# A change to a kernel

A Trainium2 kernel in Tile. Each change is traced through the code before it is run; then its result is given, and at the end why.

## The inputs

From the reference program:

~~~python
D_MODEL = 1024
BATCH = 1
SEQ = 512
DEPTH = 2
GRID_W = 64
CTX_LEN = 256
HEAD_DIM = 64
N_Q_HEADS = 8
N_KV_HEADS = 2
Q_PER_KV = N_Q_HEADS // N_KV_HEADS
ATTN_WIDTH = N_Q_HEADS * HEAD_DIM
KV_WIDTH = N_KV_HEADS * HEAD_DIM
WINDOW = 128
BLOCK = 128
ROPE_BASE = 10000.0
POOL_WINDOWS = (2, 4, 8, 16)
POOL_GROUP = 64
POOL_WIDTH = POOL_GROUP * len(POOL_WINDOWS)
CONV_WIDTH = 256
CONV_K = 31
N_BRANCH = 3
SPLIT_POOL = POOL_WIDTH
SPLIT_Q = SPLIT_POOL + ATTN_WIDTH
SPLIT_K = SPLIT_Q + KV_WIDTH
SPLIT_V = SPLIT_K + KV_WIDTH
SPLIT_CONV = SPLIT_V + 2 * CONV_WIDTH
IN_WIDTH = SPLIT_CONV + N_BRANCH * D_MODEL
D_FF = 4 * D_MODEL
ALPHA = (2 * DEPTH) ** 0.25
BETA = (8 * DEPTH) ** -0.25
LN_EPS = 1e-5
NEG = -1e30
kernel_name = "hybrid_pool_swa_conformer_deepnorm_dit"
_drawn_inputs = setup_inputs
def setup_inputs(seed: int = 0) -> dict:
    key = jax.random.key(seed)
    ks = jax.random.split(key, 32)
    f = jnp.float32
    D = D_MODEL
    def nrm(k, shape, s):
        return jax.random.normal(k, shape, f) * s
    return {
        "x": nrm(ks[0], (BATCH, SEQ, D), 1.0),
        "c": nrm(ks[1], (BATCH, D), 1.0),
        "ctx": nrm(ks[2], (BATCH, CTX_LEN, D), 1.0),
        "c_ctx": nrm(ks[3], (D,), 1.0),
        "w_mod": nrm(ks[4], (DEPTH, D, 6 * D), 0.5 * D ** -0.5),
        "b_mod": nrm(ks[5], (DEPTH, 6 * D), 0.02),
        "w_in": nrm(ks[6], (DEPTH, D, IN_WIDTH), D ** -0.5),
        "b_in": nrm(ks[7], (DEPTH, IN_WIDTH), 0.02),
        "pool_w": nrm(ks[8], (DEPTH, len(POOL_WINDOWS), POOL_GROUP, POOL_GROUP), POOL_GROUP ** -0.5),
        "pool_scale": 1.0 + nrm(ks[9], (DEPTH, POOL_WIDTH), 0.02),
        "w_pool_out": nrm(ks[10], (DEPTH, POOL_WIDTH, D), POOL_WIDTH ** -0.5),
        "attn_sink": nrm(ks[11], (DEPTH, N_Q_HEADS), 0.5),
        "w_attn_out": nrm(ks[12], (DEPTH, ATTN_WIDTH, D), ATTN_WIDTH ** -0.5),
        "conv_w": nrm(ks[13], (DEPTH, CONV_K, CONV_WIDTH), CONV_K ** -0.5),
        "conv_b": nrm(ks[14], (DEPTH, CONV_WIDTH), 0.02),
        "conv_ln_g": 1.0 + nrm(ks[15], (DEPTH, CONV_WIDTH), 0.02),
        "conv_ln_b": nrm(ks[16], (DEPTH, CONV_WIDTH), 0.02),
        "w_conv_out": nrm(ks[17], (DEPTH, CONV_WIDTH, D), CONV_WIDTH ** -0.5),
        "w_out": nrm(ks[18], (DEPTH, D, D), BETA * D ** -0.5),
        "ln1_g": 1.0 + nrm(ks[19], (DEPTH, D), 0.02),
        "ln1_b": nrm(ks[20], (DEPTH, D), 0.02),
        "w_mlp1": nrm(ks[21], (DEPTH, D, D_FF), D ** -0.5),
        "b_mlp1": nrm(ks[22], (DEPTH, D_FF), 0.02),
        "w_mlp2": nrm(ks[23], (DEPTH, D_FF, D), BETA * D_FF ** -0.5),
        "b_mlp2": nrm(ks[24], (DEPTH, D), 0.02),
        "ln2_g": 1.0 + nrm(ks[25], (DEPTH, D), 0.02),
        "ln2_b": nrm(ks[26], (DEPTH, D), 0.02),
    }
def setup_inputs(seed=0):
    import zlib
    import numpy as np
    out = dict(_drawn_inputs(seed))
    spreads = {}
    factors = {'ctx': 8.0,
     'c_ctx': 4.197,
     'b_mod': 3.352,
     'b_in': 8.0,
     'pool_scale': 8.0,
     'attn_sink': 8.0,
     'w_attn_out': 2.76,
     'conv_b': 8.0,
     'conv_ln_g': 8.0,
     'conv_ln_b': 8.0,
     'b_mlp1': 8.0,
     'b_mlp2': 8.0}
    for name, (base, spread) in spreads.items():
        noise = np.random.default_rng([zlib.crc32(name.encode()), seed]).standard_normal(out[name].shape)
        drawn = base * np.exp(spread * noise) if base else spread * noise
        out[name] = __import__('jax').numpy.asarray(drawn.astype(out[name].dtype))
    for name, factor in factors.items():
        out[name] = (out[name] * factor).astype(out[name].dtype)
    return out
~~~

## The kernel

This version passes the check below. Parts that the changes do not touch are left out, as marked.

~~~python
import heapq
from contextlib import ExitStack
import numpy as np
import concourse.bass as bass
import concourse.tile as tile
from concourse import mybir
from concourse._compat import with_exitstack
F32 = mybir.dt.float32
F32R = mybir.dt.float32r
AF = mybir.ActivationFunctionType
ALU = mybir.AluOpType
AX = mybir.AxisListType
PSUM = bass.MemoryType.PSUM
DRAM = bass.MemoryType.DRAM
P = 128
D = 1024
KD = D // P
TL, TC = 512, 256
TA = TL + TC
DEPTH = 2
NH, NKV, HD = 8, 2, 64
SCALE = HD ** -0.5
ALPHA = (2 * DEPTH) ** 0.25
EPS = 1e-5
NEG = -1e30
CK = 31
HALO = CK // 2
PADP = 8
RW = TL + 2 * PADP
RB = 5
NIN = 36
NF = 32
GRP = 4
NGRP = NF // GRP
NRING = 7
W_S = 3500
W_S3 = 12000
W_PT = 5000
W_CN = 10000
W_PV = 1800
NEXTRA = (4, 6)
W_CHAIN = ((51000, 33000, 45000, 45000, 45000, 45000),
           (30000, 42000, 30000, 30000),
           (35000, 35000, 35000, 35000, 80000, 60000))
ON_I0 = "G"
ON_I1 = "GV"
W_MOD = 13000
NST = 3
XTB = 6
WMB = 10
E_A = 100
E_B = 30
W_PP = 2800
W_PC = 0
MODV = (0, 2)
POST = 3
TAIL = 0
TAIL3 = 3
ON_L = "GV"
ON_C = "G"
MODVC = ()
W_VAL = 9000
EV_MOD = 3500
W_CONV0 = 145000
W_CONV1 = 118000
T_POOL, T_Q, T_K, T_V, T_A, T_B, T_G = 0, 2, 6, 7, 8, 10, 12
T_PRE = (T_A, T_B, T_A + 1, T_B + 1, T_POOL)
POOL_W = (2, 4, 8, 16)
SHUF = [(i + 16) % 32 for i in range(32)]
@with_exitstack
def backbone(ctx: ExitStack, tc: tile.TileContext, I: dict, out: bass.AP):
    nc = tc.nc
    V, S, G, T = nc.vector, nc.scalar, nc.gpsimd, nc.tensor
    cst = ctx.enter_context(tc.tile_pool(name="cst", bufs=1))
    ab = ctx.enter_context(tc.tile_pool(name="ab", bufs=1))
    dram = ctx.enter_context(tc.tile_pool(name="dram", bufs=1, space=DRAM))
    psa = ctx.enter_context(tc.tile_pool(name="psa", bufs=2, space=PSUM))
    cnt = {"n": 0}
    def uid(s):
        cnt["n"] += 1
        return f"{s}_{cnt['n']}"
    def bank(pool=None):
        return (pool or psa).tile([P, 512], F32, tag="ps", name=uid("ps"))
    def load(pool, ap, tag, **kw):
        t = pool.tile(list(ap.shape), F32, tag=tag, name=uid(tag), **kw)
        nc.sync.dma_start(out=t, in_=ap)
        return t
    ident = load(cst, I["ident"], "ident")
    idr = cst.tile([P, P], F32R, tag="idr", name="idr")
    V.tensor_copy(idr, ident)
    mhalf = cst.tile([P, 8], F32, tag="mhalf", name="mhalf")
    V.memset(mhalf, -0.5)
    unit = cst.tile([P, 2, 32], F32, tag="unit", name="unit")
# ... lines 94 to 96 left out
    sc = cst.tile([P, KD, 32], F32, tag="sc", name="sc")
    AB = [
        [ab.tile([P, KD, TA], F32R, tag=f"{n}{h}", name=f"act{n}{h}") for h in "hl"]
        for n in "ab"
    ]
    wp = ctx.enter_context(tc.tile_pool(name="wp", bufs=NRING))
    ring = {"n": 0, "lo": 0, "extra": None, "size": NRING, "on": "GGV", "early": 0}
    def raw():
        return wp.tile([P, 512], F32, tag="raw", name=uid("raw"), bufs=5)
    def weight_unit(ap):
        with tc.high_priority(ring["early"]):
            return weight_parts(ap)
    def weight_parts(ap):
        r = raw()
        nc.sync.dma_start(out=r, in_=ap)
        pool = wp if ring["n"] % ring["size"] < NRING else ring["extra"]
        ring["n"] += 1
        wh = pool.tile([P, 512], F32R, tag="wh", name=uid("wh"))
        wl = pool.tile([P, 512], F32R, tag="wl", name=uid("wl"))
        S.copy(wh, r)
        ring["lo"] += 1
        e = V if ring["on"][ring["lo"] % len(ring["on"])] == "V" else G
        e.tensor_tensor(out=wl, in0=r, in1=wh[:].bitcast(F32), op=ALU.subtract)
        return wh, wl
    def weight_a(ap):
        u = [weight_unit(ap[:, c:c + 512]) for c in range(0, ap.shape[1], 512)]
        def at(hl, k):
            return u[k // 4][hl][:, (k % 4) * P:(k % 4 + 1) * P]
        return at
    def mm_a_steps(w, x, ks, outs, w0=0, start=True, stop=True):
        for ps, sl in outs:
            for n, k in enumerate(ks):
                first, last = n == 0, n == len(ks) - 1
                for hl, xi in ((0, 0), (0, 1), (1, 0)):
                    T.matmul(ps, w(hl, w0 + n), x[xi][:, k, sl],
                             start=(start and first and hl == 0 and xi == 0),
                             stop=(stop and last and hl == 1))
                yield 3 * (sl.stop - sl.start)
    def mm_b_steps(ps, x, k0, n, tsl, w, cs=slice(0, 512)):
        for k in range(n):
            wh, wl = w[k][0][:, cs], w[k][1][:, cs]
            T.matmul(ps, x[0][:, k0 + k, tsl], wh, start=(k == 0), stop=False)
            T.matmul(ps, x[0][:, k0 + k, tsl], wl, start=False, stop=False)
            T.matmul(ps, x[1][:, k0 + k, tsl], wh, start=False, stop=(k == n - 1))
            yield 3 * (cs.stop - cs.start)
    modT = {}
    grow = {}
    def mod_steps(i, s, c0, n, chunk, psum=None, ps=None, row=None):
        q = n // 4
        ps = bank(psum) if ps is None else ps
        for k in range(KD):
            for j in range(4):
                if j == 0 or (j * q) % w.shape[-1] == 0:
                    w = chunk()
                    c = c0 + j * q
                    nc.sync.dma_start(out=w, in_=I["wmod"][i, s, k, :, c:c + w.shape[-1]])
                o = (j * q) % w.shape[-1]
                T.matmul(ps[32 * j:32 * j + 32, :q], sc[:, k, :], w[:, o:o + q],
                         start=(k == 0), stop=(k == KD - 1))
                if w.shape[-1] == q and j < 3:
                    yield
            yield
        mod_finish(i, s, c0, n, ps, row)
        yield
    def mod_sums_steps(i, s, chunk, psum):
        rows = 2 if i == 0 or s < 2 else 1
        acc = [chunk() for _ in range(rows)]
        for k in range(KD):
            w = chunk()
            nc.sync.dma_start(out=w, in_=I["wmod"][i, s, k])
            for r in range(rows):
                for h in range(2):
                    o, x = (t[:, h * 512:(h + 1) * 512] for t in (acc[r], w))
                    if k == 0:
                        V.tensor_scalar(out=o, in0=x, scalar1=sc[:, k, r:r + 1], scalar2=None, op0=ALU.mult)
                    else:
                        V.scalar_tensor_tensor(out=o, in0=x, scalar=sc[:, k, r:r + 1], in1=o,
                                               op0=ALU.mult, op1=ALU.add)
            yield
        ps = bank(psum)
        for r in range(rows):
            for j in range(4):
                T.matmul(ps[32 * j:32 * j + 32, :256], unit[:, r, :], acc[r][:, j * 256:(j + 1) * 256],
                         start=(r == 0), stop=(r == rows - 1))
        yield
        mod_finish(i, s, 0, D, ps, None)
        yield
    def mod_finish(i, s, c0, n, ps, row):
        q = n // 4
        if row is None:
            row = cst.tile([P, 256], F32, tag="row", name=uid("row"))
            nc.sync.dma_start(out=row, in_=I["bmod"][i, s])
        V.tensor_add(row, ps[:, :q], row)
        if s in (2, 5):
            V.tensor_scalar(out=row, in0=row, scalar1=(0.5 if s == 2 else 1.0) / ALPHA, scalar2=None,
                            op0=ALU.mult)
            d = dram.tile([2, D], F32, tag=f"g{i}{s}", name=uid("gd"))
            for j in range(4):
                nc.sync.dma_start(out=d[:, j * q:(j + 1) * q], in_=row[32 * j:32 * j + 2, :])
            grow[i, s] = d
        else:
# ... lines 198 to 200 left out
            if (i, s) not in modT:
                modT[i, s] = cst.tile([P, 2, KD], F32, tag=f"mT{i % 2}{s}", name=uid("mT"))
# ... lines 203 to 208 left out
    LS, CS = slice(0, TL), slice(TL, TA)
    def split(hi, lo, src, eh, el):
        if eh is S:
            S.copy(hi, src)
        else:
            eh.tensor_copy(hi, src)
        el.tensor_tensor(out=lo, in0=src, in1=hi.bitcast(F32), op=ALU.subtract)
    def stats(pool, n):
        return pool.tile([P, n, 6], F32, tag=f"st{n}", name=uid("st"), bufs=8 if n < 4 else 1)
    def ln_finish(pool, st, eps=EPS):
        mv = pool.tile([P, 2], F32, tag="mv", name=uid("mv"), bufs=6)
        V.bn_aggr(mv, st)
        rs = pool.tile([P, 3], F32, tag="rs", name=uid("rs"), bufs=6)
        V.tensor_scalar(out=rs[:, 0:1], in0=mv[:, 1:2], scalar1=eps, scalar2=None, op0=ALU.add)
        G.tensor_tensor(out=rs[:, 1:2], in0=rs[:, 0:1], in1=mhalf[:, 0:1], op=ALU.pow)
        V.scalar_tensor_tensor(out=rs[:, 2:3], in0=mv[:, 0:1], scalar=-1.0, in1=rs[:, 1:2],
                               op0=ALU.mult, op1=ALU.mult)
        return mv[:, 0:1], rs[:, 1:2], rs[:, 2:3]
    def ln_stats(pool, xt):
        st = stats(pool, 2)
        for h in range(2):
            V.bn_stats(st[:, h, :], xt[:, h * 512:(h + 1) * 512])
        return ln_finish(pool, st)
    def normalise(h, xt, nt, ln):
        mu, rs, nmr = ln
        if h == 0:
            V.tensor_scalar(out=nt, in0=xt, scalar1=mu, scalar2=rs, op0=ALU.subtract, op1=ALU.mult)
        else:
            S.activation(nt, xt, AF.Identity, bias=nmr, scale=rs)
    def modulate(pool, h, nt, i, s, st, dst, tt, onv):
        sh, scl = modT[i, s][:, st, :], modT[i, s + 1][:, st, :]
        ps = bank()
        for k in range(4):
            T.transpose(ps[:, k * P:(k + 1) * P], nt[:, k * P:(k + 1) * P], ident)
        hf = pool.tile([P, 4, P], F32, tag="hf", name=uid("hf"), bufs=2)
        for k in range(4):
# ... lines 245 to 249 left out
            else:
                S.activation(hf[:, k, :], src, AF.Identity, bias=sh[:, kk:kk + 1],
                             scale=scl[:, kk:kk + 1])
        sl = (slice(None), slice(4 * h, 4 * h + 4), slice(tt * P, (tt + 1) * P))
        split(dst[0][sl], dst[1][sl], hf[:, :, :], S, G)
    def glu(pool, scratch, j, ps_a, ps_b, b_in, st):
        n = TL if st == 0 else TC
        sg = scratch("sgb")
        S.activation(sg[:, :n], ps_b, AF.Sigmoid, bias=b_in[:, T_B + j:T_B + j + 1])
        gl = pool.tile([P, n + 2 * HALO], F32, tag=f"gl{st}", name=uid("gl"), bufs=2)
        G.memset(gl[:, 0:HALO], 0.0)
        G.memset(gl[:, HALO + n:], 0.0)
        mid = gl[:, HALO:HALO + n]
        S.activation(mid, ps_a, AF.Identity, bias=b_in[:, T_A + j:T_A + j + 1])
        G.tensor_tensor(out=mid, in0=mid, in1=sg[:, :n], op=ALU.mult)
        return gl
    def conv(pool, psum, cvec, gls, st):
        n = TL if st == 0 else TC
        ps = psum.tile([P, 1024], F32, tag="S", name=uid("cp"))
        accs = []
        for j in range(2):
            gl, run = gls[j, st], ps[:, j * 512:j * 512 + n]
            acc = pool.tile([P, n], F32, tag=f"ca{st}", name=uid("ca"), bufs=2)
            V.tensor_scalar(out=run, in0=gl[:, 0:n], scalar1=cvec[:, j, 0:1], scalar2=cvec[:, j, 31:32],
                            op0=ALU.mult, op1=ALU.add)
            for k in range(1, CK):
                V.scalar_tensor_tensor(out=run if k < CK - 1 else acc, in0=gl[:, k:k + n],
                                       scalar=cvec[:, j, k:k + 1], in1=run, op0=ALU.mult, op1=ALU.add)
            accs.append(acc)
        return accs
    def conv_norm(pool, scratch, cvec, accs, st, dst):
        n = TL if st == 0 else TC
        base = 0 if st == 0 else TL
        for b0 in range(0, n, 256):
            pt, pb = bank(), bank()
            for q in range(2):
                for j in range(2):
# ... lines 287 to 289 left out
            for q in range(2):
                x = pt[:, q * 256:(q + 1) * 256]
                sb = stats(pool, 1)
                V.bn_stats(sb[:, 0, :], x)
                mu, rs, _ = ln_finish(pool, sb)
                V.tensor_scalar(out=nt[:, q * 256:(q + 1) * 256], in0=x, scalar1=mu, scalar2=rs,
# ... lines 296 to 301 left out
            for j in range(2):
                g, b = cvec[:, j, 32:33], cvec[:, j, 33:34]
                y = scratch("cy")[:, :256]
                V.tensor_scalar(out=y, in0=pb[:, j * 256:(j + 1) * 256], scalar1=g, scalar2=b,
                                op0=ALU.mult, op1=ALU.add)
                sg = scratch("cs")[:, :256]
                S.activation(sg, y, AF.Sigmoid)
                V.tensor_mul(y, y, sg)
                sl = (slice(None), 2 + j, slice(base + b0, base + b0 + 256))
                split(dst[0][sl], dst[1][sl], y[:, :], V, G)
            yield 2000
    def pool_branch(scratch, j, ps, b_in, inv, st, dst):
# ... lines 314 to 339 left out
        for h in range(2):
            lvl = 2 * j + 1 + h
            r = slice(64 * h, 64 * h + 64)
            t = s[lvl]
            V.scalar_tensor_tensor(out=d[r, :], in0=t[r, PADP:PADP + n], scalar=1.0 / (1 << lvl),
                                   in1=up[r, PADP:PADP + n], op0=ALU.mult, op1=ALU.subtract)
            for e, c in ((0, 0), (1, n - 8)):
                V.tensor_mul(d[r, c:c + 8], t[r, PADP + c:PADP + c + 8], inv[r, j, e * 8:e * 8 + 8])
                V.tensor_sub(d[r, c:c + 8], d[r, c:c + 8], up[r, PADP + c:PADP + c + 8])
        sl = (slice(None), 4 + j, slice(base, base + n))
        split(dst[0][sl], dst[1][sl], d[:, :], V, G)
    def rope(sh, qf, cs):
        V.stream_shuffle(out=sh, in_=qf[:, LS], mask=SHUF)
        G.tensor_tensor(out=sh, in0=sh, in1=cs[:, 1, :], op=ALU.mult)
        V.tensor_mul(qf[:, LS], qf[:, LS], cs[:, 0, :])
        V.tensor_add(qf[:, LS], qf[:, LS], sh)
    def softmax_pv(pp, pss, g, Pt, vtiles, negm, sums, V_, sink, dst, qsl):
        es = pp.tile([P, 4], F32, tag="es", name=uid("es"), bufs=2)
# ... lines 358 to 368 left out
        def transposes(ns):
            big = pss.tile([P, 1024], F32, tag="S", name=uid("pt"))
            for n in ns:
                pt = big[:, (n % 2) * 512:(n % 2 + 1) * 512]
                for a in range(4):
                    T.transpose(pt[:, a * P:(a + 1) * P], Pt[a][:, n * P:(n + 1) * P], ident)
                pts.append(pt)
# ... lines 376 to 378 left out
        for n0 in range(0, nt, 2):
# ... lines 380 to 382 left out
            for n in ns:
                ph = pp.tile([P, 512], F32R, tag="pth", name=uid("pth"), bufs=2)
                pl = pp.tile([P, 512], F32R, tag="ptl", name=uid("ptl"), bufs=2)
# ... lines 386 to 394 left out
        t1 = pp.tile([P, 512], F32R, tag="pth", name=uid("pth"), bufs=2)[0:64, :].bitcast(F32)
        t1 = t1.rearrange("p (a q) -> p a q", a=4)
        S.copy(t1, po[64:128, :].rearrange("p (a q) -> p a q", a=4))
        ot = pp.tile([P, 2, P], F32, tag="ot", name=uid("ot"), bufs=1)
# ... lines 399 to 401 left out
        sl = (slice(None), slice(4 + 2 * g, 6 + 2 * g), qsl)
        split(dst[0][sl], dst[1][sl], ot[:, :, :], V, G)
    def attn_ctx(pp, pss, g, nb, Q, KH, KL, V_, nsink, sink, dst):
        qsl = slice(TL + nb * P, TL + (nb + 1) * P)
        s = pss.tile([P, 1024], F32, tag="S", name=uid("S"))
# ... lines 407 to 410 left out
        negm = pp.tile([P, 4], F32, tag="ngm", name=uid("ngm"), bufs=3)
        mx = pp.tile([P, 4], F32, tag="mx", name=uid("mx"), bufs=3)
        V.tensor_reduce(out=mx, in_=s.rearrange("p (a k) -> p a k", a=4), axis=AX.X, op=ALU.max)
        V.scalar_tensor_tensor(out=negm, in0=mx, scalar=-SCALE, in1=nsink[:, 4 * g:4 * g + 4],
                               op0=ALU.mult, op1=ALU.min)
        sums = pp.tile([P, 4], F32, tag="sums", name=uid("sums"), bufs=3)
        Pt = []
        for a in range(4):
            p = pp.tile([P, 640], F32, tag="P", name=uid("P"), bufs=8)
# ... lines 420 to 424 left out
    def attn_lat(pp, pss, g, n, Q, KH, KL, V_, nsink, sink, dst, masks):
# ... lines 426 to 430 left out
        negm = pp.tile([P, 4], F32, tag="ngm", name=uid("ngm"), bufs=3)
        mx = pp.tile([P, 4], F32, tag="mx", name=uid("mx"), bufs=3)
        sums = pp.tile([P, 4], F32, tag="sums", name=uid("sums"), bufs=3)
        Pt = []
        for a in range(4):
            s = pss.tile([P, 1024], F32, tag="S", name=uid("S"))
# ... lines 437 to 451 left out
            p = pp.tile([P, 640], F32, tag="P", name=uid("P"), bufs=8)
# ... lines 453 to 460 left out
    def tick(cols):
        pe["t"] += cols
        while pe["due"] and pe["due"][0][0] <= pe["t"]:
            drain(heapq.heappop(pe["due"])[2])
        if pe["pace"] is not None and pe["t"] >= pe["next"]:
            pe["next"] = pe["t"] + pe["every"]
            next(pe["pace"], None)
    def drain(steps):
        for cols in steps:
            tick(cols)
    def later(cols, steps):
        pe["n"] += 1
        heapq.heappush(pe["due"], (pe["t"] + cols, pe["n"], steps))
    def flush():
        while pe["due"]:
            drain(heapq.heappop(pe["due"])[2])
    def ready(left):
        while len(pe["due"]) > left:
            drain(heapq.heappop(pe["due"])[2])
    def pace(steps, every, start=0):
        pe["pace"], pe["every"], pe["next"] = steps, every, pe["t"] + start
    consts = {}
    def fetch(i):
        consts[i] = [load(cst, I[n] if n == "inv" else I[n][i], n)
                     for n in ("b_in", "cvec", "inv", "psc", "sink")]
    def w_phase(i, A, B, has_ctx, pre, todo):
        outs_all = [(0, LS), (1, CS)] if has_ctx else [(0, LS)]
        LC = [sl for _, sl in outs_all]
        W = TA if has_ctx else TL
        with ExitStack() as ph:
            sm = ph.enter_context(tc.tile_pool(name=f"smW{i}", bufs=1, reuse_waits="tile"))
# ... lines 492 to 494 left out
            nsink = sm.tile([P, NH], F32, tag="nsink", name=uid("nsink"))
            V.tensor_scalar(out=nsink, in0=sink, scalar1=-1.0, scalar2=None, op0=ALU.mult)
            bg = sm.tile([P, 3 * KD], F32, tag="bg", name=uid("bg"))
            V.tensor_scalar(out=bg, in0=b_in[:, T_G:], scalar1=0.5, scalar2=None, op0=ALU.mult)
            mg = ph.enter_context(tc.tile_pool(name=f"mg{i}", bufs=4 if todo else 6, reuse_waits="tile"))
            sgd = [dram.tile([P, W], F32, tag=f"sg{i}{m}", name=uid("sgd")) for m in range(KD)]
            mfd = [dram.tile([P, W], F32, tag=f"mf{i}{m}", name=uid("mfd")) for m in range(KD)]
            mix = ph.enter_context(ExitStack())
            kv = mix.enter_context(tc.tile_pool(name=f"kv{i}", bufs=1, reuse_waits="tile"))
            t12 = mix.enter_context(ExitStack())
            cp = t12.enter_context(tc.tile_pool(name=f"cp{i}", bufs=1, side="right", reuse_waits="tile"))
            def scratch(name):
                return cp.tile([P, RW], F32, tag="t", name=uid(name), bufs=RB)
# ... lines 508 to 512 left out
            psg = ph.enter_context(tc.tile_pool(name=f"psg{i}", bufs=2, space=PSUM, reuse_waits="tile"))
            pss = mix.enter_context(tc.tile_pool(name=f"pss{i}", bufs=2, space=PSUM, reuse_waits="tile"))
            if todo:
                pace((x for s in todo[:1] for x in mod_steps(i, s, 0, D, lambda: mg.tile(
                    [P, W], F32, tag="sg", name=uid("wm"))[:, :512])), 10000, 20000)
            def proj(t, sls):
                w = weight_a(I["win"][i, t])
                o = [(bank(psg)[:, :sl.stop - sl.start], sl) for sl in sls]
                drain(mm_a_steps(w, A, range(KD), o))
                return [x[0] for x in o]
            pend = []
            def gate_steps(m, b, w2=None, ks=(), done=None):
                t = KD * b + m
                w = weight_a(I["win"][i, T_G + t])
                g = mg.tile([P, W], F32, tag="sg", name=uid("sg"))
# ... lines 528 to 536 left out
                return g
            def piece(w, ks, w0, g, o, done):
                while ks[0] not in mixed:
                    yield None
                yield from branch_steps(w, ks, w0, g, [o], psg)
                if done:
                    done(g)
            def branch_steps(w, ks, w0, g, outs, pool):
                for _, sl in outs:
                    ps = bank(pool)[:, :sl.stop - sl.start]
                    yield from mm_a_steps(w, B, ks, [(ps, sl)], w0)
                    V.scalar_tensor_tensor(out=g[:, sl], in0=g[:, sl], scalar=1.0, in1=ps,
                                           op0=ALU.add, op1=ALU.mult)
# ... lines 550 to 554 left out
                def merge(m, e):
                    G.tensor_tensor(out=d[m], in0=d[m], in1=e, op=ALU.add)
                    nc.sync.dma_start(out=mfd[m], in_=d.pop(m))
# ... lines 558 to 565 left out
            def weight_half(m):
                w = weight_unit(I["wbr"][i, m][:, 0:4 * P])
                return lambda hl, k: w[hl][:, k * P:(k + 1) * P]
            mixed = set()
            other = gated_steps()
            def cover(cols):
                while cols > 0:
                    c = next(other, None)
                    if c is None:
                        return
                    tick(c)
                    cols -= c
            cs = load(kv, I["cs"], "cs")
            masks = kv.tile([P, 2, P], F32R, tag="masks", name=uid("masks"))
            KH = [kv.tile([P, TA], F32R, tag=f"kh{g}", name=uid("kh")) for g in range(NKV)]
            KL = [kv.tile([P, TA], F32R, tag=f"kl{g}", name=uid("kl")) for g in range(NKV)]
            V_ = kv.tile([P, 6, NKV, P], F32R, tag="V", name=uid("V"))
            def evac(ps, t):
                qf = kv.tile([P, TA], F32, tag="qf", name=uid("qf"))
                for st, p_ in enumerate(ps):
                    sl = (LS, CS)[st]
                    S.activation(qf[:, sl], p_, AF.Identity, bias=b_in[:, t:t + 1])
                return qf
            def query(Q, g, jj, temp):
                t = T_Q + 2 * g + jj
                qf = evac(proj(t, LC), t)
                rope(temp, qf, cs)
                for par in range(2):
                    r = slice(64 * par, 64 * par + 64)
                    ro = slice(64 - 64 * par, 128 - 64 * par)
                    q = Q[2 * jj + par]
                    S.copy(q[r, :W], qf[r, :W])
                    V.tensor_tensor(out=q[ro, :W], in0=qf[r, :W], in1=q[r, :W].bitcast(F32),
                                    op=ALU.subtract)
# ... lines 600 to 610 left out
            def values():
                pt = pss.tile([P, 1024], F32, tag="S", name=uid("vt"))
                for t in range(6):
                    T.transpose(pt[:, t * P:(t + 1) * P], vf[:, t * P:(t + 1) * P], ident)
                src = pt[:, :6 * P].rearrange("p (t g d) -> p t g d", t=6, g=NKV)
                for g in range(NKV):
                    for t in (slice(0, 4), slice(4, 6)):
                        vh, vl = (V_[:, t, g, c:c + 64] for c in (0, 64))
                        S.copy(vh, src[:, t, g, :])
                        V.tensor_tensor(out=vl, in0=src[:, t, g, :], in1=vh.bitcast(F32), op=ALU.subtract)
                yield 0
# ... lines 622 to 631 left out
            Q = [kv.tile([P, W], F32R, tag=f"q{a}", name=uid("q")) for a in range(4)]
# ... lines 633 to 637 left out
            def pool_products():
                for j in range(2):
                    pw = scratch("pw")[:, :P]
                    nc.sync.dma_start(out=pw, in_=I["poolw"][i, j])
                    pwh = cp.tile([P, P], F32R, tag="pwh", name=uid("pwh"))
                    pwl = cp.tile([P, P], F32R, tag="pwl", name=uid("pwl"))
# ... lines 644 to 656 left out
            accs = {st: conv(cp, pss, cvec, gls, st) for st, _ in outs_all}
            cover((W_CONV0 if has_ctx else W_CONV1) - W_PC)
            for wait in pool_products():
                cover(wait)
# ... lines 661 to 668 left out
            pp = mix.enter_context(tc.tile_pool(name=f"pp{i}", bufs=1, side="right", reuse_waits="tile"))
            if todo:
                for _ in pe["pace"]:
                    pass
                pace((x for s in todo[1:] for x in mod_steps(i, s, 0, D, lambda: pp.tile(
                    [P, 256], F32, tag="wm", name=uid("wm"), bufs=3))), EV_MOD)
            def items():
                for g in range(NKV):
                    if g:
                        Q[:] = [kv.tile([P, W], F32R, tag=f"q{a}", name=uid("q")) for a in range(4)]
                        for jj in range(2):
                            query(Q, g, jj, pp.tile([P, TL], F32, tag="rt", name=uid("rt"), bufs=1))
                    for n in range(4):
                        yield attn_lat(pp, pss, g, n, Q, KH, KL, V_, nsink, sink, B, masks)
                        if has_ctx and n % 2:
                            yield attn_ctx(pp, pss, g, n // 2, Q, KH, KL, V_, nsink, sink, B)
            queue, flight = items(), {"n": 0, "scores": False, "busy": False, "products": None, "held": []}
            def launch():
                while flight["n"] < 2 and not flight["scores"] and not flight["busy"]:
                    flight["busy"] = True
                    x = next(queue, None)
                    flight["busy"] = False
                    if x is None:
                        return
                    flight["n"] += 1
                    flight["scores"] = True
                    later(0, block_steps(x))
            def block_steps(x):
                r = next(x, 0)
                if r is None:
                    flight["scores"] = False
                    later(0, block_steps(x))
                    launch()
# ... lines 702 to 707 left out
                elif r[0] == "products":
                    if flight["products"]:
                        flight["held"].append(resume(x))
                    else:
                        yield from resume(x)
# ... lines 713 to 715 left out
            def resume(x):
                flight["products"] = x
                yield from block_steps(x)
            launch()
            while pe["due"]:
                c = next(other, None)
                if c is None:
                    drain(heapq.heappop(pe["due"])[2])
                else:
                    tick(c)
# ... lines 726 to 730 left out
            pace(None, 0)
            ring["on"] = "GV"
            fin = ph.enter_context(tc.tile_pool(name=f"fin{i}", bufs=3, reuse_waits="tile"))
            drain(other)
            for m in range(KD):
                w = weight_a(I["wbr"][i, m][:, 4 * P:8 * P])
                g = fin.tile([P, W], F32, tag="g", name=uid("fg"))
                nc.sync.dma_start(out=g, in_=sgd[m])
                d = fin.tile([P, W], F32, tag="d", name=uid("fd"))
                nc.sync.dma_start(out=d, in_=mfd[m])
                drain(branch_steps(w, (4, 5, 6, 7), 0, g, outs_all, psg))
                V.tensor_add(d, d, g)
                split(A[0][:, m, :W], A[1][:, m, :W], d[:, :], S, G)
# ... lines 744 to 746 left out
            pace(None, 0)
    xres = {}
    def m_phase(i, A, B, has_ctx, last, todo):
        NT = 6 if has_ctx else 4
        ph = ExitStack()
        psp = ExitStack()
        wx = ph.enter_context(tc.tile_pool(name=f"wx{i}", bufs=NEXTRA[not has_ctx], reuse_waits="tile"))
        sm = ph.enter_context(tc.tile_pool(name=f"smM{i}", bufs=1, reuse_waits="tile"))
        bcp = ph.enter_context(tc.tile_pool(name=f"bc{i}", bufs=4, side="right", reuse_waits="tile"))
        psb = psp.enter_context(tc.tile_pool(name=f"psbM{i}", bufs=5, space=PSUM, reuse_waits="tile"))
        psm = psp.enter_context(tc.tile_pool(name=f"psmM{i}", bufs=1, space=PSUM, reuse_waits="tile"))
        ring.update(extra=wx, size=NRING + NEXTRA[not has_ctx], n=0)
        ws = [weight_unit(I["wout"][i, 0, k]) for k in range(KD)]
        b1 = load(sm, I["b1"][i], "b1")
        def bcast(ap, name):
            t = bcp.tile([P, D], F32, tag="bc", name=uid(name))
            nc.sync.dma_start(out=t, in_=ap.partition_broadcast(P))
            return t
        def rows(tag):
            return [sm.tile([P, D], F32, tag="R", name=uid(tag), bufs=NT) for _ in range(NT)]
        def temp(name):
            return sm.tile([P, 512], F32, tag="t5", name=uid(name), bufs=4)
        def half(src, h):
            t = temp("xh")
            nc.sync.dma_start(out=t, in_=src[:, h * 512:(h + 1) * 512])
            return t
        def post(y, st, lng, lnb, mode=POST):
            mu, rs, nmr = ln_finish(sm, st, EPS / ALPHA ** 2)
            for h in range(2):
                yh, hs = y[:, h * 512:h * 512 + 512], slice(h * 512, h * 512 + 512)
                if (mode >> h) & 1:
                    V.scalar_tensor_tensor(out=yh, in0=yh, scalar=mu, in1=lng[:, hs],
                                           op0=ALU.subtract, op1=ALU.mult)
                    V.scalar_tensor_tensor(out=yh, in0=yh, scalar=rs, in1=lnb[:, hs],
                                           op0=ALU.mult, op1=ALU.add)
                else:
                    S.activation(yh, yh, AF.Identity, bias=nmr, scale=rs)
                    V.tensor_mul(yh, yh, lng[:, hs])
                    G.tensor_tensor(out=yh, in0=yh, in1=lnb[:, hs], op=ALU.add)
        def norm_mod(y, li, s, tt, wait):
            ln = ln_stats(sm, y)
            for h in range(2):
                yh = y[:, h * 512:(h + 1) * 512]
                normalise(1, yh, yh, ln)
            p0 = tc.cur_priority
            def transposes():
                for h in range(2):
                    with tc.high_priority(tc.cur_priority - p0):
                        modulate(sm, h, y[:, h * 512:(h + 1) * 512], li, s, tt // 4, B, tt,
                                 MODVC if s == 0 else MODV)
                    yield 1024
            later(wait, transposes())
        gb = [bcast(grow[i, 2][st], "g1") for st in range(2 if has_ctx else 1)]
        lng, lnb = bcast(I["ln1_g"][i], "lng"), bcast(I["ln1_b"][i], "lnb")
        R = rows("R")
        sts = [stats(sm, 2) for _ in range(NT)]
        x1d = [dram.tile([P, D], F32, tag=f"x1_{i}_{tt}", name=uid("x1d")) for tt in range(NT)]
        passes = [(0, range(2)), (1, range(4)), (0, range(2, 4))]
        if has_ctx:
            passes = [(0, range(2)), (1, range(4)), (0, range(2, NT)), (1, range(4, NT))]
        seen = set()
        for h, tts in passes:
            if seen:
                ring["early"] = E_A
                ws = [weight_unit(I["wout"][i, h, k]) for k in range(KD)]
                ring["early"] = 0
            hs = slice(h * 512, (h + 1) * 512)
            for tt in tts:
                xh = half(xres[tt], h)
                ps = bank(psb)
                drain(mm_b_steps(ps, A, 0, KD, slice(tt * P, (tt + 1) * P), ws))
                V.tensor_mul(ps, ps, gb[tt // 4][:, hs])
                V.tensor_add(R[tt][:, hs], ps, xh)
                V.bn_stats(sts[tt][:, h, :], R[tt][:, hs])
                if tt in seen:
                    post(R[tt], sts[tt], lng, lnb)
                    nc.sync.dma_start(out=x1d[tt], in_=R[tt])
                    norm_mod(R[tt], i, 3, tt, W_CHAIN[0 if has_ctx else 1][tt])
                seen.add(tt)
        acc = None
        streams = [LS] + ([CS] if has_ctx else [])
        def hidden(ps, sl, ft, k):
            n = sl.stop - sl.start
            r = temp("hr")[:, :n]
            S.activation(r, ps, AF.Relu, bias=b1[:, ft:ft + 1])
            S.activation(r, r, AF.Square)
            split(A[0][:, k, sl], A[1][:, k, sl], r, V, V)
        def mlp1(ft, sls, w=None):
            w = w or weight_a(I["w1"][i, ft])
            for sl in sls:
                ps = bank(psb)[:, :sl.stop - sl.start]
                drain(mm_a_steps(w, B, range(KD), [(ps, sl)]))
                hidden(ps, sl, ft, ft % (2 * GRP))
        def mlp2(g, ws, tts, hs=(0, 1), outer=False):
            order = [(h, tt) for tt in tts for h in hs] if outer else [(h, tt) for h in hs for tt in tts]
            for h, tt in order:
                if (g, h) not in ws:
                    ws[g, h] = [weight_unit(I["w2"][i, g, h, k]) for k in range(GRP)]
                parts = [slice(0, 512)]
                if last and done.get((tt, h)) == NGRP - 1 and tt == NT - 1:
                    parts = [slice(0, 256), slice(256, 512)]
                pss = []
                for cs in parts:
                    pss.append(bank(psb)[:, cs])
                    drain(mm_b_steps(pss[-1], A, (g * GRP) % (2 * GRP), GRP, slice(tt * P, (tt + 1) * P),
                                     ws[g, h], cs))
                ps = pss[0]
                hs_ = slice(h * 512, (h + 1) * 512)
                a = acc[tt][:, hs_]
                done[tt, h] = done.get((tt, h), 0) + 1
                if done[tt, h] < NGRP:
                    V.tensor_add(a, ps, a)
                    if done[tt, h] == NGRP - 1:
                        V.tensor_mul(a, a, gb[tt // 4][:, hs_])
                        G.tensor_tensor(out=a, in0=a, in1=half(x1d[tt], h), op=ALU.add)
                    continue
                for cs, ps in zip(parts, pss):
                    V.tensor_mul(ps, ps, gb[tt // 4][:, hs_][:, cs])
                    V.tensor_add(a[:, cs], ps, a[:, cs])
                st = sts[tt]
                m = st.shape[1] // 2
                for n in range(m):
                    V.bn_stats(st[:, h * m + n, :], a[:, n * 512 // m:(n + 1) * 512 // m])
                if done[tt, 1 - h] < NGRP:
                    continue
                post(acc[tt], sts[tt], lng, lnb, POST if not last else TAIL3 if tt == NT - 1 else TAIL)
                if last:
                    for q in range(2):
                        qs = slice(q * 512, q * 512 + 512)
                        nc.sync.dma_start(out=out[tt * P:(tt + 1) * P, qs], in_=acc[tt][:, qs])
                    continue
                if tt < 4:
                    xres[tt] = dram.tile([P, D], F32, tag=f"x2_{i}_{tt}", name=uid("x2d"))
                    nc.sync.dma_start(out=xres[tt], in_=acc[tt])
                norm_mod(acc[tt], i + 1, 0, tt, W_CHAIN[2][tt])
        done = {}
        w = [weight_a(I["w1"][i, f]) for f in range(GRP)]
        acc = rows("acc")
        for t in acc:
            nc.sync.dma_start(out=t, in_=I["b2"][i].partition_broadcast(P))
        w2s = {}
        for n, sl in enumerate([slice(0, 256), slice(256, 512)] + ([CS] if has_ctx else [])):
            ready(2 if n == 0 or (n == 1 and has_ctx) else 0)
            for f in range(len(w)):
                mlp1(f, [sl], w[f])
            if n == 0 and not has_ctx:
                mlp2(0, w2s, range(2), (0,))
            if n == 1 and has_ctx:
                w.append(weight_a(I["w1"][i, GRP]))
                mlp1(GRP, [LS], w[GRP])
        ring["on"] = "GGV"
        if todo:
            pace((x for a in todo for x in mod_sums_steps(*a, lambda: bcp.tile(
                [P, D], F32, tag="bc", name=uid("wm")), psm)), W_MOD)
        for g in range(NGRP):
            if len(w) <= (g + 1) * GRP < NF:
                mlp1((g + 1) * GRP, streams)
            if g == NGRP - 2:
                if todo:
                    for _ in pe["pace"]:
                        pass
                pace(None, 0)
                gb = [bcast(grow[i, 5][st], "g2") for st in range(2 if has_ctx else 1)]
                lng, lnb = bcast(I["ln2_g"][i], "lng"), bcast(I["ln2_b"][i], "lnb")
                sts = [stats(sm, 4 if last and tt == NT - 1 else 2) for tt in range(NT)]
            if g == 0 and not has_ctx:
                mlp2(g, w2s, range(2, 4), (0,))
                mlp2(g, w2s, range(4), (1,))
            elif g < NGRP - 2 or (g == NGRP - 2 and not has_ctx):
                mlp2(g, w2s, range(NT))
            elif g == NGRP - 2:
                mlp2(g, w2s, range(4))
            else:
                ring["on"] = ON_L
                mlp2(g, w2s, range(4), outer=True)
                if has_ctx:
                    ring["on"] = ON_C
                    mlp2(g, w2s, range(4, NT))
                    w2s = {}
                    ring["early"] = E_B
                    mlp2(g - 1, w2s, range(4, NT))
                    ring["early"] = 0
            w2s = {k: v for k, v in w2s.items() if k[0] >= g}
            for f in range(1, GRP):
                if g + 1 < NGRP:
                    mlp1((g + 1) * GRP + f, streams)
        pre = None
        if not last:
            ws = [weight_a(I["win"][i + 1, t]) for t in T_PRE]
            pss = [bank(psb) for _ in T_PRE]
            for c in (0, 256):
                ready(2 if c else 4)
                for w, ps in zip(ws, pss):
                    drain(mm_a_steps(w, B, range(KD), [(ps[:, c:c + 256], slice(c, c + 256))]))
            flush()
            fetch(i + 1)
            pre = {"ps": pss, "close": psp.close}
        ring.update(extra=None, size=NRING, n=0)
        ph.close()
        if last:
            psp.close()
        return pre
    A, B = AB
    for tt in range(6):
        xres[tt] = I["x"][tt * P:(tt + 1) * P, :] if tt < 4 else I["ctx"][(tt - 4) * P:(tt - 3) * P, :]
    ring["on"] = "V"
    with tc.manual_schedule(engines={mybir.EngineType.PE}):
        psp = ExitStack()
        psb = psp.enter_context(tc.tile_pool(name="psb", bufs=5, space=PSUM, reuse_waits="tile"))
        with tc.tile_pool(name="init", bufs=1, reuse_waits="tile") as ip, \
                tc.tile_pool(name="psi", bufs=1, space=PSUM, reuse_waits="tile") as psi:
# ... lines 958 to 960 left out
            nT = ip.tile([P, KD, TA], F32, tag="nT", name="nT")
            xts = []
            for tt in range(6):
                xts.append(ip.tile([P, D], F32, tag="xt", name=uid("xt"), bufs=6))
                nc.sync.dma_start(out=xts[tt], in_=xres[tt])
            brow = load(ip, I["bmod0"], "brow")
            def mods(c):
                pm = bank(psi)
                for n, s in enumerate((1, 0)):
                    yield from mod_steps(0, s, c * 512, 512, lambda: ip.tile(
                        [P, 512], F32, tag="wm", name=uid("wm"), bufs=WMB), ps=pm[:, n * 256:n * 256 + 256],
                        row=brow[:, 2 * s + c, :])
            def scale_shift(ks, st, sl, e):
                for k in ks:
                    sh, scl = modT[0, 0][:, st, k:k + 1], modT[0, 1][:, st, k:k + 1]
                    S.activation(A[0][:, k, sl], nT[:, k, sl], AF.Identity, bias=sh, scale=scl)
                    V.tensor_scalar(out=nT[:, k, sl], in0=nT[:, k, sl], scalar1=scl, scalar2=sh,
                                    op0=ALU.mult, op1=ALU.add)
                    e.tensor_tensor(out=A[1][:, k, sl], in0=nT[:, k, sl], in1=A[0][:, k, sl].bitcast(F32),
                                    op=ALU.subtract)
            steps = mods(0)
            for tt in range(6):
                ln = ln_stats(ip, xts[tt])
                for h in range(2):
                    hs = xts[tt][:, h * 512:(h + 1) * 512]
                    normalise(h, hs, hs, ln)
                    ps = bank()
                    for k in range(4):
                        T.transpose(ps[:, k * P:(k + 1) * P], hs[:, k * P:(k + 1) * P], ident)
# ... lines 990 to 997 left out
            for _ in steps:
                pass
            pres = [bank(psb) for _ in T_PRE]
            for c in range(2):
                ring["on"] = (ON_I0, ON_I1)[c]
                ws = [weight_a(I["win"][0, t][:, c * 512:c * 512 + 512]) for t in T_PRE]
                scale_shift(range(4 * c, 4 * c + 4), 0, LS, V)
                steps = mods(1) if c == 0 else iter(())
                parts = [mm_a_steps(w, A, range(4 * c, 4 * c + 4), [(ps, LS)], start=not c, stop=c > 0)
                         for w, ps in zip(ws, pres)]
                for _ in range(4):
                    for p in parts:
# ... lines 1010 to 1018 left out
        for i in range(DEPTH):
            last = i == DEPTH - 1
            w_phase(i, A, B, not last, pre, () if i else (2, 3, 4))
            todo = [] if last else [(i, 5)] + [(i + 1, s) for s in range(6)]
            pre = m_phase(i, A, B, not last, last, todo)
            A, B = B, A
def _pack(inp):
    f = np.float32
    a = {k: np.asarray(v) for k, v in inp.items()}
    o = {"x": a["x"][0], "ctx": a["ctx"][0]}
    cT = np.zeros((P, KD, 32), f)
# ... lines 1030 to 1039 left out
    def cols(w, n):
        return w.reshape(DEPTH, KD, P, n, P).transpose(0, 3, 2, 1, 4).reshape(DEPTH, n, P, KD * P)
    o["win"] = cols(a["w_in"], NIN)
    o["b_in"] = a["b_in"].reshape(DEPTH, NIN, P).transpose(0, 2, 1)
# ... lines 1044 to 1057 left out
    o["wout"] = a["w_out"].reshape(DEPTH, KD, P, 2, 512).transpose(0, 3, 1, 2, 4)
    o["w1"] = cols(a["w_mlp1"], NF)
    o["b1"] = a["b_mlp1"].reshape(DEPTH, NF, P).transpose(0, 2, 1)
    o["w2"] = a["w_mlp2"].reshape(DEPTH, NGRP, GRP, P, 2, 512).transpose(0, 1, 4, 2, 3, 5)
    o["b2"] = a["b_mlp2"]
    for k in ("ln1_g", "ln1_b", "ln2_g", "ln2_b"):
# ... lines 1064 to 1071 left out
    sign = np.where(e < 16, f(-1), f(1))[:, None]
    o["cs"] = np.stack([np.cos(ang), np.sin(ang) * sign], axis=1).astype(f)
    q, k = np.arange(P)[:, None], np.arange(P)[None]
    o["masks"] = np.concatenate([np.where(k >= q, 0, NEG), np.where(k <= q, 0, NEG)], axis=1).astype(f)
    iv = np.zeros((P, 2, 16), f)
    for g, w in enumerate(POOL_W):
        tt = np.arange(8)
# ... lines 1079 to 1083 left out
    o["inv"] = iv
    return {k: np.ascontiguousarray(v, dtype=v.dtype) for k, v in o.items()}
def kernel(**inputs):
    import concourse.bacc as bacc
    from concourse.bass_utils import run_bass_kernel_spmd
    arrays = {f"in_{k}": v for k, v in _pack(inputs).items()}
    nc = bacc.Bacc("TRN2", target_bir_lowering=False, num_devices=1, dynamic_dma_scratch_size=512)
    I = {
        k[3:]: nc.dram_tensor(k, v.shape, mybir.dt.from_np(v.dtype), kind="ExternalInput").ap()
        for k, v in arrays.items()
    }
    out = nc.dram_tensor("out_0", (TL, D), F32, kind="ExternalOutput").ap()
    with tile.TileContext(nc) as tc:
        backbone(tc, I, out)
    r = run_bass_kernel_spmd(nc, [arrays], core_ids=[0])
    return np.asarray(r.results[0]["out_0"]).reshape(1, TL, D)
~~~

## The check

Each version is built for the chip and then run in the instruction-level simulator with its race detector on. The run must end, and the outputs must be finite and agree with the reference within bounds. A version can fail by a data race, a semaphore race, a deadlock, NaN or inf, wrong values, a read of memory that it has not written, or a refusal by the build. The simulator fills memory that was never written with NaN and refuses most reads of bytes that still belong to an earlier tile. Tile gives a tile its slot at its first write; tiles of one tag take their slots in the order in which the code first writes them, while other ready work may be reordered; a deadlock over slots is found when the kernel is built.

## Change 1, to the kernel above

~~~diff
--- before.py
+++ after.py
@@ -38,7 +38,7 @@
 W_PT = 5000
 W_CN = 10000
 W_PV = 1800
-NEXTRA = (4, 6)
+NEXTRA = (4, 8)
 W_CHAIN = ((51000, 33000, 45000, 45000, 45000, 45000),
            (30000, 42000, 30000, 30000),
            (35000, 35000, 35000, 35000, 80000, 60000))
@@ -132,12 +132,12 @@
                              start=(start and first and hl == 0 and xi == 0),
                              stop=(stop and last and hl == 1))
                 yield 3 * (sl.stop - sl.start)
-    def mm_b_steps(ps, x, k0, n, tsl, w, cs=slice(0, 512)):
+    def mm_b_steps(ps, x, k0, n, tsl, w, cs=slice(0, 512), start=True, stop=True):
         for k in range(n):
             wh, wl = w[k][0][:, cs], w[k][1][:, cs]
-            T.matmul(ps, x[0][:, k0 + k, tsl], wh, start=(k == 0), stop=False)
+            T.matmul(ps, x[0][:, k0 + k, tsl], wh, start=(start and k == 0), stop=False)
             T.matmul(ps, x[0][:, k0 + k, tsl], wl, start=False, stop=False)
-            T.matmul(ps, x[1][:, k0 + k, tsl], wh, start=False, stop=(k == n - 1))
+            T.matmul(ps, x[1][:, k0 + k, tsl], wh, start=False, stop=(stop and k == n - 1))
             yield 3 * (cs.stop - cs.start)
     modT = {}
     grow = {}
@@ -863,22 +863,46 @@
                 for cs, ps in zip(parts, pss):
                     V.tensor_mul(ps, ps, gb[tt // 4][:, hs_][:, cs])
                     V.tensor_add(a[:, cs], ps, a[:, cs])
-                st = sts[tt]
-                m = st.shape[1] // 2
-                for n in range(m):
-                    V.bn_stats(st[:, h * m + n, :], a[:, n * 512 // m:(n + 1) * 512 // m])
-                if done[tt, 1 - h] < NGRP:
-                    continue
-                post(acc[tt], sts[tt], lng, lnb, POST if not last else TAIL3 if tt == NT - 1 else TAIL)
-                if last:
-                    for q in range(2):
-                        qs = slice(q * 512, q * 512 + 512)
-                        nc.sync.dma_start(out=out[tt * P:(tt + 1) * P, qs], in_=acc[tt][:, qs])
-                    continue
-                if tt < 4:
-                    xres[tt] = dram.tile([P, D], F32, tag=f"x2_{i}_{tt}", name=uid("x2d"))
-                    nc.sync.dma_start(out=xres[tt], in_=acc[tt])
-                norm_mod(acc[tt], i + 1, 0, tt, W_CHAIN[2][tt])
+                finish(tt, h)
+        def finish(tt, h):
+            hs_ = slice(h * 512, (h + 1) * 512)
+            a, st = acc[tt][:, hs_], sts[tt]
+            m = st.shape[1] // 2
+            for n in range(m):
+                V.bn_stats(st[:, h * m + n, :], a[:, n * 512 // m:(n + 1) * 512 // m])
+            if done[tt, 1 - h] < NGRP:
+                return
+            post(acc[tt], sts[tt], lng, lnb, POST if not last else TAIL3 if tt == NT - 1 else TAIL)
+            if last:
+                for q in range(2):
+                    qs = slice(q * 512, q * 512 + 512)
+                    nc.sync.dma_start(out=out[tt * P:(tt + 1) * P, qs], in_=acc[tt][:, qs])
+                return
+            if tt < 4:
+                xres[tt] = dram.tile([P, D], F32, tag=f"x2_{i}_{tt}", name=uid("x2d"))
+                nc.sync.dma_start(out=xres[tt], in_=acc[tt])
+            norm_mod(acc[tt], i + 1, 0, tt, W_CHAIN[2][tt])
+        def context_end(g, ws):
+            tts = range(4, NT)
+            pss = {(tt, h): bank(psb) for tt in tts for h in range(2)}
+            for gg, first in ((g, True), (g - 1, False)):
+                for h in range(2):
+                    if (gg, h) not in ws:
+                        ring["early"] = 0
+                        ws[gg, h] = [weight_unit(I["w2"][i, gg, h, k]) for k in range(GRP)]
+                        ring["early"] = 0
+                    for tt in tts:
+                        ps, hs_ = pss[tt, h], slice(h * 512, (h + 1) * 512)
+                        drain(mm_b_steps(ps, A, (gg * GRP) % (2 * GRP), GRP, slice(tt * P, (tt + 1) * P),
+                                         ws[gg, h], start=first, stop=not first))
+                        done[tt, h] += 1
+                        if not first:
+                            x1 = half(x1d[tt], h)
+                            V.tensor_add(ps, ps, acc[tt][:, hs_])
+                            V.tensor_mul(ps, ps, gb[1][:, hs_])
+                            V.tensor_add(acc[tt][:, hs_], ps, x1)
+                            finish(tt, h)
+                    del ws[gg, h]
         done = {}
         w = [weight_a(I["w1"][i, f]) for f in range(GRP)]
         acc = rows("acc")
@@ -887,13 +911,18 @@
         w2s = {}
         for n, sl in enumerate([slice(0, 256), slice(256, 512)] + ([CS] if has_ctx else [])):
             ready(2 if n == 0 or (n == 1 and has_ctx) else 0)
-            for f in range(len(w)):
+            for f in range(GRP):
                 mlp1(f, [sl], w[f])
-            if n == 0 and not has_ctx:
-                mlp2(0, w2s, range(2), (0,))
+            if not has_ctx:
+                if n == 0:
+                    mlp2(0, w2s, range(2), (0,))
+                    w.append(weight_a(I["w1"][i, GRP]))
+                mlp1(GRP, [sl], w[GRP])
             if n == 1 and has_ctx:
                 w.append(weight_a(I["w1"][i, GRP]))
                 mlp1(GRP, [LS], w[GRP])
+            if n == 2:
+                mlp1(GRP, [sl], w[GRP])
         ring["on"] = "GGV"
         if todo:
             pace((x for a in todo for x in mod_sums_steps(*a, lambda: bcp.tile(
@@ -921,11 +950,7 @@
                 mlp2(g, w2s, range(4), outer=True)
                 if has_ctx:
                     ring["on"] = ON_C
-                    mlp2(g, w2s, range(4, NT))
-                    w2s = {}
-                    ring["early"] = E_B
-                    mlp2(g - 1, w2s, range(4, NT))
-                    ring["early"] = 0
+                    context_end(g, w2s)
             w2s = {k: v for k, v in w2s.items() if k[0] >= g}
             for f in range(1, GRP):
                 if g + 1 < NGRP:
~~~

### Trace

1. Diff, in order.
   - `NEXTRA = (4, 8)`: pool `wx1` in the last layer goes from 6 to 8 slots for each of tags `wh` and `wl`.
   - `mm_b_steps`: new `start` and `stop` arguments, reaching the PSUM accumulation flags.
   - The end of `mlp2` moves into `finish(tt, h)`: `sts`, `acc`, `out`, `xres`, `norm_mod`.
   - New `context_end(g, ws)`: four `psb` banks, weights `ws[7, h]` and `ws[6, h]`, `done`, `x1d`, `gb[1]`.
   - Preamble loop: `range(GRP)`, with hidden tile `GRP` computed early when `has_ctx` is false.
   - Group loop: `context_end(g, w2s)` replaces two `mlp2` calls, `w2s = {}` and the `E_B` setting.

2. Space for `NEXTRA`. Growth is 2 slots x 2 tags x 2048 = 8192 bytes.
   - Last m phase: `ab` 4 x 24576 = 98304; `wp` (5 + 7 + 7) x 2048 = 38912; `wx` 32768; `R` 4 x 4096 = 16384; `t5` 8192; `hf` 4096; `bc` 16384. The sum is 215040, and the printed small tiles add roughly 5 KiB, giving about 220 KB.
   - The kernel sets `dynamic_dma_scratch_size=512`. The init phase of the passing version, with `nT`, six `xt`, ten `wm` and at least 4096 bytes of `brow`, already sums to 210944 plus constants, above 208 KiB, so the larger scratch is not reserved.
   - 224 KiB is 229376, so about 8 KiB remains. Space closes on the printed tiles.

3. Accumulation flags. Defaults `start=True, stop=True` leave old callers as they were. In `context_end` the pass over `gg = 7` has `start=True, stop=False`, and `gg = 6` has `start=False, stop=True`. Can another group clear the bits between the passes? The Trainium skill's PSUM page says a `first_mm` matmul clears its whole 2 KiB bank. Each of the four `bank(psb)` tiles is its own full bank, and 4 of 5 slots are held, so no other group enters one of them.

4. `finish`. The body is the moved block, with `continue` turned into `return`, and `a`, `st` recomputed from `acc[tt]` and `sts[tt]`. In the `mlp2` caller nothing follows the call, so control matches. `done` is assigned later in the enclosing function but before the first call. This part closes.

5. Preamble, last layer. Do the extra units fit the ring of 7 + 8 = 15?
   - `wout` takes units 0..23 over three passes, `w[0..3]` 24..31, `w2[0,0]` 32..35, `w[4]` 36..37.
   - `w[0]` (24, 25) is read again at n = 1. Unit 37 replaces unit 22, a `wout` weight whose readers are earlier on the PE. Units 24..37 are 14 live, within 15.
   - At g = 0, `len(w)` is 5 and `5 <= 4` is false, so tile 4 is not recomputed. Both halves, 0:256 and 256:512, were written to A index 4 at n = 0 and n = 1, before group 1 reads them.
   - `w2[0,1]` then takes 38..41, replacing 23..26, whose readers ended at n = 1.

6. Preamble with context. `range(GRP)` plus `if n == 2: mlp1(GRP, [sl], w[GRP])` yields the same five calls as the former `range(len(w))`, and n = 2 exists only with `has_ctx`.

7. Arithmetic in `context_end`. Entering it, `done[4, h]` and `done[5, h]` are 6, since groups 0..5 covered `range(NT)` and group 6 only `range(4)`. They become 7, then 8. The value is (ps + acc) * gb + x1, equal to the old split form. At `finish(4, 0)`, `done[4, 1]` is 7, so it returns after the statistics; at `finish(4, 1)` both are 8 and `post` runs. A holds groups 6 (k 0..3) and 7 (k 4..7): `(6*4) % 8 = 0` and `(7*4) % 8 = 4`, both intact. Correct.

8. Weights in `context_end`. Does `if (gg, h) not in ws` load group 6 again?
   - At g = 6 with context, `elif g == NGRP - 2: mlp2(g, w2s, range(4))` stores `w2s[6, 0]` and `w2s[6, 1]`, four units each.
   - Afterwards `w2s = {k: v for k, v in w2s.items() if k[0] >= g}` with g = 6 keeps both keys.
   - At g = 7, `mlp2(g, w2s, range(4), outer=True)` adds `(7, 0)` and `(7, 1)`. No filter runs before `context_end(g, w2s)`.
   - The removed line `w2s = {}` was what forced the reload. It is gone, and `del ws[gg, h]` removes only the key just used. So the test is false for `(6, 0)` and `(6, 1)`, and the tiles loaded back at g = 6 are read.

9. Can those tiles still hold their slots? Layer 0 has `NRING + NEXTRA[0]` = 7 + 4 = 11 slots for `wh`, and the same for `wl`.
   - Call the group-6 units u..u+7. `mlp1(29)`, `mlp1(30)` and `mlp1(31)` take u+8..u+13, and `(7, 0)`, `(7, 1)` take u+14..u+21.
   - In ring order, u+11 needs the slot of u. That slot is freed only after the last reader of u, a matmul of the `gg = 6` pass. PE order is fixed by `tc.manual_schedule(engines={mybir.EngineType.PE})`, and that matmul follows the one of `mlp1(30)` that reads u+11.

10. Would a freer choice of slots escape? Group 6 holds 8 units until the `gg = 6` pass. With `outer=True`, order (tt 0, h 0), (tt 0, h 1), (tt 1, h 0) uses both halves of group 7 at once, and `context_end` reads them again before group 6. So 8 + 8 = 16 units must be live together, against 11. No assignment fits: the write of a group-7 tile waits for a group-6 release, which waits for a PE matmul behind the reader of that group-7 tile. The cycle holds on every schedule.

11. The other new accesses: `half(x1d[tt], h)` reads DRAM written in the `wout` passes, and `t5` rotates with ordinary readers. `gb[1]` was loaded at g = 6. VectorE reads one PSUM operand per instruction in `V.tensor_add(ps, ps, acc...)`, with the other in SBUF.

12. Weighing: space, flags, preamble and arithmetic close. The retained group-6 weights ask for 16 live units in an 11-slot ring, and this is certain. The forecast is a slot deadlock found when the kernel is built, before any value is computed.

Verdict before the run: it deadlocks (chance of passing: 4 in 100).

### Result

The version deadlocked.

~~~text
DeadlockException: Deadlock detected!
Tile wh_1912_10638 (needed by I-10640, InstTensorCopy from kernel.py::116) is waiting for a slot of tag 'wh' of pool 'wx0' (bufs=4); all of that tag's slots are held by wh_1855_10308, wh_1858_10314, wh_1861_10320, wh_1872_10398.
Tile raw_1940_10760 (needed by I-10761, InstDMACopy from kernel.py::111) is waiting for a slot of tag 'raw' of pool 'wp' (bufs=5); all of that tag's slots are held by raw_1911_10636, raw_1914_10642, raw_1921_10708, raw_1924_10714, raw_1937_10754.
Tile wh_1938_10756 (needed by I-10758, InstTensorCopy from kernel.py::116) is waiting for a slot of tag 'wh' of pool 'wp' (bufs=7); all of that tag's slots are held by wh_1852_10302, wh_1875_10404, wh_1878_10410, wh_1881_10416, wh_1928_10722, wh_1931_10728, wh_1935_10750.
If the tiles on a line above must be live at the same time, raise bufs= for their tag or give some of them another tag.
  line 1121, in kernel: with tile.TileContext(nc) as tc:
~~~

## Trying a fix

Steps 8 to 10 found this fault. `wh_1852` to `wh_1861` and `wh_1872` to `wh_1881` are group 6's eight units: four fill `wx0`, blocking `wh_1912`; four sit among `wp`'s seven, blocking `wh_1938`. Group 6 must be reloaded, so only group 7's keys may reach `context_end`.

~~~diff
--- before.py
+++ after.py
@@ -951,4 +951,5 @@
                 if has_ctx:
                     ring["on"] = ON_C
+                    w2s = {k: v for k, v in w2s.items() if k[0] == g}
                     context_end(g, w2s)
             w2s = {k: v for k, v in w2s.items() if k[0] >= g}
~~~

Group 6's first copies now end with `mlp2(6, w2s, range(4))`; `context_end` reloads four units per half behind group 7's matmuls. The eight group-7 units fit 11 slots, and the PE readers that each reload waits for are all earlier. Four accumulators fit five `psb` banks. The main remaining risk is the slots of the last layer's 15-slot ring, which this failure may have hidden; its 14 live units should fit. Chance of passing: 88 in 100.

The patched version passed the check.

The pass confirms that reloading group 6 ends the cycle, and that the last layer's ring and space fit. The patched version was not run on a chip. The patch cures the fault for the check and gives up only the reuse of group 6's resident weights; the reload keeps the change's `ring["early"] = 0`, so `E_B` stays unused. The filter after `mlp2` could drop group 6 instead, with `k[0] > g`; that form was not run.

## Why change 1 failed

The rule is Tile's: the release of a tile depends on all its accessors, so a slot is freed only after its tile's last reader. A dictionary lookup that finds an old tile therefore moves its release to the new reader. The former `w2s = {}` protected these lines, because it left `mlp2` at g = 6 as the last reader of the first group-6 tiles. The former `E_B` line set only the reload's priority.

On a chip. The build stops while the instructions are being ordered, so no program exists and nothing reaches a chip.

The trace in hindsight. The forecast was right. Step 8 decided it, and step 10's count of 8 + 8 = 16 live units against 11 slots also holds. Step 9 is false in "u+11 needs the slot of u": the code's modulus picks only the pool, and a tile takes any free slot of its tag there. Unit u is wh_1852 in `wp`, where three slots were not group 6's, and u+11 is not among the waiting tiles. The first blocked unit is u+12, wh_1912, the first unit of `mlp1(31)`, because `wx0` held u+1 to u+4. Step 5's "Unit 37 replaces unit 22" and "replacing 23..26" lean on the same ring order; the step's count of 14 still holds pool by pool, with units 30 to 36 in the seven slots of `wp` and units 24 to 29 and 37 in seven of the eight of `wx1`. Step 2's "at least 4096 bytes of `brow`" is too high: `mod_finish` adds `row` to `ps[:, :q]` with q = 128, so the four rows indexed show 2048 bytes and the init sum is 208896 plus constants. The space conclusion of step 2 for layer 1 is borne out by the patched version, which keeps `NEXTRA` and built.

To carry over. When a change gives a tile a later last reader, as a dropped reset of a tile dictionary does, list the tiles that are now held longer. Count them, pool by pool, together with the other tiles that must be live beside them before that reader in the fixed PE order, and compare the count with the slots of their tag.
